# A change to a kernel

A Trainium2 kernel in Tile for eight cores. Each change is traced through the code before it is run; then its result is given, and at the end why.

## The reference

~~~python
import jax, jax.numpy as jnp
from jax import lax
import numpy as np
D_MODEL = 2048
BATCH = 1
SEQ = 512
DEPTH = 1
CONV_WIDTH = D_MODEL // 2
CONV_K = 3
HEAD_DIM = 128
ATTN_WIDTH = D_MODEL // 2
N_HEADS = ATTN_WIDTH // HEAD_DIM
D_FF = 4 * D_MODEL
BLOCK_Q = 128
EPS = 1e-6
SPLIT_SIZES = (CONV_WIDTH, CONV_WIDTH, CONV_WIDTH,
               ATTN_WIDTH, ATTN_WIDTH, ATTN_WIDTH,
               N_HEADS, D_MODEL, D_MODEL)
IN_COLS = sum(SPLIT_SIZES)
SPLIT_POINTS = tuple(int(v) for v in np.cumsum(SPLIT_SIZES)[:-1])
kernel_name = "hybrid_conv_fox_gated_block"
def rmsnorm(x, g):
    xf = x.astype(jnp.float32)
    y = xf * lax.rsqrt(jnp.mean(xf * xf, axis=-1, keepdims=True) + EPS)
    return (y * g.astype(jnp.float32)).astype(x.dtype)
def causal_dwconv(u, w):
    s = u.shape[1]
    up = jnp.pad(u, ((0, 0), (CONV_K - 1, 0), (0, 0)))
    y = w[0] * up[:, 0:s, :]
    for j in range(1, CONV_K):
        y = y + w[j] * up[:, j:j + s, :]
    return y
def forgetting_attention(q, k, v, log_f):
    b, s, h, d = q.shape
    nb = s // BLOCK_Q
    c = jnp.cumsum(log_f, axis=1).transpose(0, 2, 1)
    qh = q.transpose(0, 2, 1, 3)
    kh = k.transpose(0, 2, 1, 3)
    vh = v.transpose(0, 2, 1, 3)
    scale = float(d) ** -0.5
    q_blocks = qh.reshape(b, h, nb, BLOCK_Q, d).transpose(2, 0, 1, 3, 4)
    c_blocks = c.reshape(b, h, nb, BLOCK_Q).transpose(2, 0, 1, 3)
    k_pos = jnp.arange(s)
    def one_block(args):
        qb, cb, i = args
        logits = jnp.einsum('bhqd,bhkd->bhqk', qb, kh).astype(jnp.float32) * scale
        logits = logits + cb[..., :, None] - c[..., None, :]
        q_pos = i * BLOCK_Q + jnp.arange(BLOCK_Q)
        causal = k_pos[None, :] <= q_pos[:, None]
        logits = jnp.where(causal, logits, -jnp.inf)
        p = jax.nn.softmax(logits, axis=-1)
        return jnp.einsum('bhqk,bhkd->bhqd', p.astype(vh.dtype), vh)
    out = lax.map(one_block, (q_blocks, c_blocks, jnp.arange(nb)))
    return out.transpose(1, 0, 3, 2, 4).reshape(b, s, h * d)
def setup_float32(seed: int = 0) -> dict:
    key = jax.random.key(0)
    ks = jax.random.split(key, 14)
    nrm = jax.random.normal
    x = nrm(ks[0], (BATCH, SEQ, D_MODEL), jnp.float32)
    g_mix = 1.0 + 0.02 * nrm(ks[1], (DEPTH, D_MODEL), jnp.float32)
    w_in = nrm(ks[2], (DEPTH, D_MODEL, IN_COLS), jnp.float32) * D_MODEL ** -0.5
    b_f = 2.0 + 0.5 * nrm(ks[3], (DEPTH, N_HEADS), jnp.float32)
    b_gate = 0.02 * nrm(ks[4], (DEPTH, 2 * D_MODEL), jnp.float32)
    conv_w = nrm(ks[5], (DEPTH, CONV_K, CONV_WIDTH), jnp.float32) * CONV_K ** -0.5
    w_conv_out = nrm(ks[6], (DEPTH, CONV_WIDTH, D_MODEL), jnp.float32) * CONV_WIDTH ** -0.5
    w_attn_out = nrm(ks[7], (DEPTH, ATTN_WIDTH, D_MODEL), jnp.float32) * ATTN_WIDTH ** -0.5
    w_mix_out = nrm(ks[8], (DEPTH, D_MODEL, D_MODEL), jnp.float32) * D_MODEL ** -0.5
    g_mlp = 1.0 + 0.02 * nrm(ks[9], (DEPTH, D_MODEL), jnp.float32)
    w_ff1 = nrm(ks[10], (DEPTH, D_MODEL, D_FF), jnp.float32) * D_MODEL ** -0.5
    w_ff2 = nrm(ks[11], (DEPTH, D_FF, D_MODEL), jnp.float32) * D_FF ** -0.5
    g_final = 1.0 + 0.02 * nrm(ks[12], (D_MODEL,), jnp.float32)
    return {"x": x, "g_mix": g_mix, "w_in": w_in, "b_f": b_f, "b_gate": b_gate,
            "conv_w": conv_w, "w_conv_out": w_conv_out, "w_attn_out": w_attn_out,
            "w_mix_out": w_mix_out, "g_mlp": g_mlp, "w_ff1": w_ff1, "w_ff2": w_ff2,
            "g_final": g_final}
def reference_float32(x, g_mix, w_in, b_f, b_gate, conv_w, w_conv_out, w_attn_out,
              w_mix_out, g_mlp, w_ff1, w_ff2, g_final):
    b, s, _ = x.shape
    for l in range(DEPTH):
        h = rmsnorm(x, g_mix[l])
        z = jnp.einsum('bsd,dc->bsc', h, w_in[l])
        cb, cc, cv, q, k, v, f_logit, gate_c, gate_a = jnp.split(z, SPLIT_POINTS, axis=-1)
        conv_y = cb * causal_dwconv(cc * cv, conv_w[l])
        conv_branch = jnp.einsum('bsc,cd->bsd', conv_y, w_conv_out[l])
        log_f = jax.nn.log_sigmoid(f_logit.astype(jnp.float32) + b_f[l].astype(jnp.float32))
        attn = forgetting_attention(q.reshape(b, s, N_HEADS, HEAD_DIM),
                                    k.reshape(b, s, N_HEADS, HEAD_DIM),
                                    v.reshape(b, s, N_HEADS, HEAD_DIM), log_f)
        attn_branch = jnp.einsum('bsc,cd->bsd', attn, w_attn_out[l])
        gc = jax.nn.sigmoid(gate_c + b_gate[l, :D_MODEL])
        ga = jax.nn.sigmoid(gate_a + b_gate[l, D_MODEL:])
        merged = gc * conv_branch + ga * attn_branch
        x = x + jnp.einsum('bsd,de->bse', merged, w_mix_out[l])
        h = rmsnorm(x, g_mlp[l])
        u = jnp.square(jax.nn.relu(jnp.einsum('bsd,df->bsf', h, w_ff1[l])))
        x = x + jnp.einsum('bsf,fd->bsd', u, w_ff2[l])
    return rmsnorm(x, g_final)
_drawn_inputs = setup_float32
def setup_float32(seed=0):
    import zlib
    import numpy as np
    out = dict(_drawn_inputs(seed))
    spreads = {}
    factors = {'g_mix': 2.867, 'b_gate': 8.0, 'g_mlp': 11.716, 'g_final': 8.474}
    for name, (base, spread) in spreads.items():
        noise = np.random.default_rng([zlib.crc32(name.encode()), seed]).standard_normal(out[name].shape)
        drawn = base * np.exp(spread * noise) if base else spread * noise
        out[name] = __import__('jax').numpy.asarray(drawn.astype(out[name].dtype))
    for name, factor in factors.items():
        out[name] = (out[name] * factor).astype(out[name].dtype)
    return out
def setup_inputs():
    return {k: jnp.asarray(v).astype(jnp.bfloat16) for k, v in setup_float32(0).items()}
def reference(**inputs):
    out = reference_float32(**{k: v.astype(jnp.float32) for k, v in inputs.items()})
    return jax.tree.map(lambda v: v.astype(jnp.bfloat16), out)
~~~

## The kernel

This version passes the check below. Lines that stand in the diff are not repeated here, as marked.

~~~python
from contextlib import ExitStack
import concourse.bass as bass
from concourse import mybir
BF = mybir.dt.bfloat16
F32 = mybir.dt.float32
ACT = mybir.ActivationFunctionType
ALU = mybir.AluOpType
ET = mybir.EngineType
AX = mybir.AxisListType
C8 = ("core_a", "core_b", "hbm")
GROUPS = [list(range(8))]
D, S, KT = 2048, 512, 16
EPS = 1e-6
NEG = -1e30
NLE = "natural_log_exp_and_others"
SYNC = mybir.DependencyInfo(mybir.DependencyClass.Sync, mybir.DependencyReason.DATA)
def input_shard_spec():
    return {
        "x": (None, C8, None),
        "b_f": (None, C8),
        "conv_w": (None, None, C8),
        "w_conv_out": (None, None, C8),
        "w_attn_out": (None, None, C8),
# ... lines 24 to 30 stand in the diff
    out = outs[0]
    x = ins["x"][0]
    w_in = ins["w_in"][0].rearrange("(k p) c -> p k c", p=128)
    with (
        tc.sbuf_pool(name="const", bufs=1) as cp,
        tc.sbuf_pool(name="wts", bufs=1) as wp,
        tc.sbuf_pool(name="act", bufs=1) as ap,
        tc.sbuf_pool(name="tmp", bufs=3) as tp,
        tc.psum_pool(name="mm", bufs=1) as mmp,
        tc.psum_pool(name="att", bufs=4) as atp,
        tc.manual_schedule(engines={ET.PE, ET.Activation, ET.DVE, ET.SP}),
    ):
        banks = [mmp.tile([128, 512], F32, name=f"bank{i}") for i in range(4)]
        turn = iter(range(10**6))
        def bank():
            return banks[next(turn) % 4]
        def after(dma, ins):
            tc.add_manual_dep(dma.ins, ins.ins.name, SYNC, reason="load paced by compute")
        head = ap.tile([128, 4, 1024], BF, name="head", tag="gm0")
        xs = head[:, 0]
        vrow = cp.tile([16, 128], BF, name="vrow")
        vrow2 = cp.tile([9, 128], BF, name="vrow2")
        nc.sync.dma_start(out=xs, in_=x.rearrange("t (h c) -> (t h) c", h=2))
        nc.sync.dma_start(out=vrow[:], in_=ins["g_mix"][0].rearrange("(k p) -> k p", p=128))
        apid = nc.scalar.partition_id()
        pid = nc.sync.partition_id()
        def load_in(name, off, width, n):
            t = wp.tile([128, KT, width], BF, name=name, tag="w8" if n == 256 else "w4", bufs=2 if n == 256 else 6)
            loads.append(nc.sync.dma_start(out=t[:, :, 0:n], in_=w_in[:, :, bass.ds(pid * n + off, n)]))
            return t
        loads = []
        wgc = wp.tile([128, KT, 256], BF, name="wgc", tag="w8", bufs=2)
        for k in (0, 8):
            nc.scalar.dma_start(out=wgc[:, k:k + 4, :], in_=w_in[:, k:k + 4, bass.ds(apid * 256 + 6152, 256)])
        nc.scalar.preload_act_table_set(NLE)
        nc.sync.dma_start(out=wgc[:, 4:8, :], in_=w_in[:, 4:8, bass.ds(pid * 256 + 6152, 256)])
        bf_c = cp.tile([128, 1], BF, name="bf_c")
        gfin = cp.tile([128, 256], BF, name="gfin")
        xw = ap.tile([128, 2 * D], BF, name="xw", tag="gm1")[0:64, 0:D]
        idb = cp.tile([128, 128], BF, name="idb")
        nc.gpsimd.memset(idb[:], 0.0)
        nc.gpsimd.affine_select(out=idb[:], in_=idb[:], compare_op=ALU.not_equal, fill=1.0, base=0,
                                pattern=[[-1, 128]], channel_multiplier=1)
        idf = cp.tile([128, 128], F32, name="idf")
        onef = cp.tile([128, 128], F32, name="onef")
        upf = cp.tile([128, 128], F32, name="upf")
        maskb = cp.tile([128, 128], BF, name="maskb")
        bones = cp.tile([128, 128], F32, name="bones")
        pairs = cp.tile([128, 128], F32, name="pairs")
        zb = cp.tile([128, 512], BF, name="zb")
        epsc = cp.tile([128, 1], F32, name="epsc")
        nc.vector.memset(zb[:], 0.0)
        red2 = cp.tile([128, 64], F32, name="red2")
        nc.vector.tensor_reduce(out=red2[:], in_=idb[:].rearrange("p (t h) -> p t h", h=2), axis=AX.X, op=ALU.add)
        nc.vector.tensor_copy(pairs[:].rearrange("p (t h) -> p t h", h=2),
                              red2[:].unsqueeze(2).to_broadcast([128, 64, 2]))
        nc.vector.memset(epsc[:], EPS)
        nc.gpsimd.tensor_copy(idf[:], idb[:])
        nc.gpsimd.memset(onef[:], 1.0)
        nc.gpsimd.affine_select(out=upf[:], in_=onef[:], compare_op=ALU.is_ge, fill=0.0, base=0,
                                pattern=[[1, 128]], channel_multiplier=-1)
        nc.gpsimd.affine_select(out=maskb[:], in_=zb[:, 0:128], compare_op=ALU.is_ge, fill=NEG, base=0,
                                pattern=[[-1, 128]], channel_multiplier=1)
        def open_group(dsts):
            group = ExitStack()
            cc = group.enter_context(tc.collective(replica_groups=GROUPS, shared_outs=dsts, sems=len(dsts)))
            return group, cc, iter(cc.sems)
        def gather(grp, dst, src, pattern="R p f -> S p R f", **kw):
            _, cc, sems = grp
            s = next(sems)
            inc = cc.remote_dma_broadcast_einops(dst, src, remote_sem=s, repeat=pattern, **kw)
            cc.wait_inc(s, inc, acquire=[dst])
        def alltoall(grp, dst, src, pattern, sizes):
            _, cc, sems = grp
            s = next(sems)
            inc = cc.remote_dma_broadcast_einops(dst, src, remote_sem=s, rearrange=pattern, sizes=sizes)
            cc.wait_inc(s, inc, acquire=[dst])
        hT = ap.tile([128, 4, 8, 4, 64], BF, name="hT", tag="hx")
        KS = [[h * 8 + 2 * q + j for h in range(2) for j in range(2)] for q in range(4)]
        r1b = ap.tile([128, S], F32, name="r1b")
        r1s = ap.tile([128, S], F32, name="r1s")
        xo = ap.tile([64, 8, 256], BF, name="xo")
        g0 = open_group([hT[:, 0], hT[:, 1], hT[:, 2], hT[:, 3], r1b[:], xo[:]])
        def rstd(o, ss, n):
            t = tp.tile([128, n], F32, name="lnv", tag="lnv")
            nc.scalar.activation(out=t[:], in_=ss, func=ACT.Ln, bias=epsc[:], scale=1.0 / D)
            nc.scalar.activation(out=o, in_=t[:], func=ACT.Exp, scale=-0.5)
        vecs = cp.tile([128, 16], F32, name="vecs")
        ss1 = cp.tile([128, 1], F32, name="ss1")
        r1 = cp.tile([128, 1], F32, name="r1")
        def keep_busy(n, w=512):
            warm = bank()
            for _ in range(n):
                nc.tensor.matmul(warm[:, 0:w], lhsT=zb[:, 0:128], rhs=zb[:, 0:w], start=True, stop=True)
        keep_busy(5)
        vps = atp.tile([128, 16], BF, name="vps", tag="att")
        nc.tensor.transpose(vps[:], vrow[:], idb[0:16, 0:16])
        nc.vector.tensor_copy(vecs[:], vps[:])
        nc.scalar.activation(out=head[:, 1], in_=xs, func=ACT.Square, accum_out=ss1[:])
        evac = []
        for q in range(4):
            ps = atp.tile([128, 2, 128], BF, name="ps", tag="att")
            for j in range(2):
                nc.tensor.transpose(ps[:, j, :], xs[:, (2 * q + j) * 128:(2 * q + j + 1) * 128], idb[:])
            own = head[:, 2, q * 256:(q + 1) * 256].rearrange("p (j t) -> p j t", j=4)
            evac.append(nc.vector.tensor_tensor(
                out=own.rearrange("p (h j) t -> p h j t", h=2), in0=ps[:].rearrange("p j (t h) -> p h j t", h=2),
                in1=vecs[:].rearrange("p (h j) -> p h j", h=2)[:, :, 2 * q:2 * q + 2].unsqueeze(3).to_broadcast([128, 2, 2, 64]),
                op=ALU.mult))
            gather(g0, hT[:, q], own, "R p j t -> S p R j t")
            keep_busy(1, 256)
        rps = atp.tile([128, 1], F32, name="rps", tag="att")
        nc.tensor.matmul(rps[:], lhsT=pairs[:], rhs=ss1[:], start=True, stop=True)
        keep_busy(2)
        rstd(r1[:], rps[:], 1)
        dgr = cp.tile([128, 64], F32, name="dgr")
        nc.vector.tensor_scalar(out=dgr[:], in0=idf[:].rearrange("p (t h) -> p t h", h=2)[:, :, 0], scalar1=r1[:],
                                scalar2=None, op0=ALU.mult)
        rrow = atp.tile([128, 64], F32, name="rrow", tag="att")
        nc.tensor.matmul(rrow[:], lhsT=onef[:], rhs=dgr[:], start=True, stop=True)
        rown = cp.tile([128, 64], F32, name="rown")
        rsent = nc.scalar.copy(out=rown[:], in_=rrow[:])
        gather(g0, r1b[:].rearrange("p (r t) -> p r t", r=8), rown[:], "R p t -> S p R t")
        after(nc.sync.dma_start(out=wgc[:, 12:16, :], in_=w_in[:, 12:16, bass.ds(pid * 256 + 6152, 256)]), evac[0])
        wq = load_in("wq", 3072, 128, 128)
        after(loads[0], evac[3])
        for h in range(2):
            nc.sync.dma_start(
                out=vrow2[5 + 2 * h:7 + 2 * h, :],
                in_=ins["b_gate"][0][bass.ds(pid * 256 + h * D, 256)].rearrange("(m p) -> m p", p=128))
        nc.sync.dma_start(out=vrow2[0:2, :], in_=ins["g_mlp"][0].rearrange("(k p) -> k p", p=128))
        nc.sync.dma_start(out=vrow2[2:5, :], in_=ins["conv_w"][0])
        with nc.allow_non_contiguous_dma(reason="small"):
            nc.sync.dma_start(out=bf_c[:], in_=ins["b_f"][:, :].to_broadcast([128, 1]))
        wk = load_in("wk", 4096, 128, 128)
        after(loads[1], rsent)
        wv = load_in("wv", 5120, 130, 128)
        with nc.allow_non_contiguous_dma(reason="one column"):
            nc.sync.dma_start(out=wv[:, :, 128:129], in_=w_in[:, :, bass.ds(pid + 6144, 1)])
        nc.sync.dma_start(out=xw, in_=x)
        wcc = load_in("wcc", 1024, 128, 128)
# ... lines 172 to 200 stand in the diff
        def bcast_rows(dst, col):
            ps = atp.tile([128, 512], F32, name="bc", tag="att")
            for j in range(4):
                dg = tp.tile([128, 128], F32, name="dg", tag="dg", bufs=2)
                nc.vector.tensor_scalar(out=dg[:], in0=idf[:], scalar1=col[:, j:j + 1], scalar2=None, op0=ALU.mult)
                nc.tensor.matmul(ps[:, j * 128:(j + 1) * 128], lhsT=onef[:], rhs=dg[:], start=True, stop=True)
            nc.vector.tensor_copy(dst, ps[:])
        def proj(w, lo, t0=0, n=512, hook=(-1, None)):
            ps = bank()
            for k in range(KT):
                if k == hook[0]:
                    hook[1]()
                q, j = k // 4, k % 4
                last = nc.tensor.matmul(ps[:, 0:n], lhsT=w[:, KS[q][j], lo:lo + 128],
                                        rhs=hT[:, q, t0 // 64:(t0 + n) // 64, j, :], start=(k == 0), stop=(k == KT - 1))
            return ps, last
        gates = ap.tile([128, 4, S], F32, name="gates", tag="gu")
        def gate_out(ps, g, t0, n):
            t = tp.tile([128, S], F32, name="gt", tag="gt", bufs=2)
            nc.vector.tensor_tensor(out=t[:, 0:n], in0=ps[:, 0:n], in1=r1b[:, t0:t0 + n], op=ALU.mult)
            nc.scalar.activation(out=gates[:, g, t0:t0 + n], in_=t[:, 0:n], func=ACT.Sigmoid, bias=bgf[:, g:g + 1])
        hs = [ap.tile([128, 2, 4, S], BF, name=f"hs{i}", tag="t8", bufs=2) for i in range(2)]
        early = [bank() for m in range(2)]
        for q in range(4):
            for m in range(2):
                for j in range(4):
                    nc.tensor.matmul(early[m][:], lhsT=wgc[:, KS[q][j], m * 128:(m + 1) * 128], rhs=hT[:, q, :, j, :],
                                     start=(q + j == 0), stop=(q + j == 6))
            nc.vector.tensor_copy(hs[q // 2][:, q % 2].rearrange("p j (r t) -> p r j t", r=8), hT[:, q])
        qT = ap.tile([128, S], BF, name="qT")
        kT = ap.tile([128, S], BF, name="kT")
        ps, _ = proj(wq, 0)
        v2 = atp.tile([128, 9], BF, name="v2", tag="att")
        nc.tensor.transpose(v2[:], vrow2[:], idb[0:9, 0:9])
        nc.vector.tensor_copy(vec2[:], v2[:])
        nc.vector.tensor_copy(bff[:], bf_c[:])
        for m in range(2):
            gate_out(early[m], m, 0, 512)
        nc.scalar.preload_act_table_set(NLE)
        nc.vector.tensor_tensor(out=qT[:], in0=ps[:], in1=r1b[:], op=ALU.mult)
        nc.vector.tensor_tensor(out=r1s[:], in0=r1b[:], in1=r1b[:], op=ALU.mult)
        ps, _ = proj(wk, 0)
        nc.vector.tensor_tensor(out=kT[:], in0=ps[:], in1=r1b[:], op=ALU.mult)
        r1c = cp.tile([128, 4], F32, name="r1c")
        rcp = atp.tile([128, 4], F32, name="rcp", tag="att")
        for b in range(4):
            nc.tensor.matmul(rcp[:, b:b + 1], lhsT=r1b[:, b * 128:(b + 1) * 128], rhs=idf[:, 0:1], start=True, stop=True)
        nc.vector.tensor_copy(r1c[:], rcp[:])
        v = ap.tile([128, 4, 128], BF, name="v")
        fl = cp.tile([128, 4], F32, name="fl")
        for b in range(4):
            ps = bank()
            for k in range(KT):
                q, j = k // 4, k % 4
                nc.tensor.matmul(ps[:, 0:129], lhsT=hs[q // 2][:, q % 2, j, b * 128:(b + 1) * 128], rhs=wv[:, KS[q][j], 0:129],
                                 start=(k == 0), stop=(k == KT - 1))
            nc.vector.tensor_scalar(out=fl[:, b:b + 1], in0=ps[:, 128:129], scalar1=r1c[:, b:b + 1], scalar2=bff[:],
                                    op0=ALU.mult, op1=ALU.add)
            nc.vector.tensor_scalar(out=v[:, b, :], in0=ps[:, 0:128], scalar1=r1c[:, b:b + 1], scalar2=None, op0=ALU.mult)
        ga_all = [ap.tile([128, 8, 512], BF, name=f"ga_all{h}", tag=f"gm{h}") for h in range(2)]
        mg_all = [ap.tile([128, 8, 512], BF, name=f"mg_all{h}", tag="t8", bufs=2) for h in range(2)]
        mg = [ap.tile([128, 512], BF, name=f"mg{h}") for h in range(2)]
        h2 = [ap.tile([128, 512], BF, name=f"h2{h}") for h in range(2)]
        x2t = ap.tile([128, 4, 256], BF, name="x2t")
        x2r = ap.tile([128, 4, 256], BF, name="x2r")
        g1 = open_group([ga_all[0][:], ga_all[1][:]])
        nabs = cp.tile([128, 4], F32, name="nabs")
        nc.vector.scalar_tensor_tensor(out=nabs[:], in0=fl[:], scalar=-1.0, in1=fl[:], op0=ALU.mult, op1=ALU.min)
        ef = cp.tile([128, 4], F32, name="ef")
        nc.scalar.activation(out=ef[:], in_=nabs[:], func=ACT.Exp)
        lf = cp.tile([128, 4], F32, name="lf")
        nc.scalar.activation(out=lf[:], in_=ef[:], func=ACT.Ln, bias=1.0)
        logf = cp.tile([128, 4], F32, name="logf")
        nc.vector.scalar_tensor_tensor(out=logf[:], in0=fl[:], scalar=0.0, in1=lf[:], op0=ALU.min, op1=ALU.subtract)
        pref = cp.tile([128, 4], F32, name="pref")
        nc.vector.memset(pref[:, 0:1], 0.0)
        for j in range(1, 4):
            nc.vector.tensor_tensor(out=pref[:, j:j + 1], in0=pref[:, j - 1:j], in1=logf[:, j - 1:j], op=ALU.add)
        ca = [ap.tile([128, 2, 256], BF, name=f"ca{h}") for h in range(2)]
        ncb = ap.tile([128, S], F32, name="ncb")
        scale = float(128) ** -0.5
        def scores(bs):
            mid = []
            for b in bs:
                w = 128 * (b + 1)
                sp = atp.tile([128, 512], F32, name="sp", tag="att")
                nc.tensor.matmul(sp[:, 0:w], lhsT=qT[:, b * 128:(b + 1) * 128], rhs=kT[:, 0:w], start=True, stop=False)
                nc.tensor.matmul(sp[:, b * 128:w], lhsT=idb[:], rhs=maskb[:], start=False, stop=True)
                lg = tp.tile([128, 512], F32, name="lg", tag="lg", bufs=2)
                nc.vector.scalar_tensor_tensor(out=lg[:, 0:w], in0=sp[:, 0:w], scalar=scale, in1=ncb[:, 0:w],
                                               op0=ALU.mult, op1=ALU.add)
                nmx = tp.tile([128, 1], F32, name="nmx", tag="nmx")
                nc.vector.tensor_reduce(out=nmx[:], in_=lg[:, 0:w], axis=AX.X, op=ALU.max, negate=True)
                pe = tp.tile([128, 512], F32, name="pe", tag="pe", bufs=2)
                sm = tp.tile([128, 1], F32, name="sm", tag="sm")
                nc.scalar.activation(out=pe[:, 0:w], in_=lg[:, 0:w], func=ACT.Exp, bias=nmx[:], accum_out=sm[:])
                mid.append((w, pe, sm))
            out = []
            for w, pe, sm in mid:
                rs = tp.tile([128, 1], F32, name="rs", tag="rs")
                nc.vector.reciprocal(out=rs[:], in_=sm[:])
                pb = tp.tile([128, 512], BF, name="pb", tag="pb", bufs=2)
                nc.vector.tensor_scalar(out=pb[:, 0:w], in0=pe[:, 0:w], scalar1=rs[:], scalar2=None, op0=ALU.mult)
                out.append(pb)
            return out
        def weigh_t(b, pb):
            pt = atp.tile([128, 4, 128], BF, name="pt", tag="att")
            for j in range(b + 1):
                nc.tensor.transpose(pt[:, j, :], pb[:, j * 128:(j + 1) * 128], idb[:])
            pts = tp.tile([128, 4, 128], BF, name="pts", tag="pts", bufs=2)
            nc.vector.tensor_copy(pts[:, 0:b + 1, :], pt[:, 0:b + 1, :])
            return pts
        def weigh_v(b, pts):
            op = atp.tile([128, 512], F32, name="op", tag="att")
            for j in range(b + 1):
                last = nc.tensor.matmul(op[:, 0:128], lhsT=v[:, j, :], rhs=pts[:, j, :], start=(j == 0), stop=(j == b))
            nc.scalar.copy(out=ca[b // 2][:, 1, (b % 2) * 128:(b % 2 + 1) * 128], in_=op[:, 0:128])
            return last
        negc = cp.tile([128, 4], F32, name="negc")
        def running_sum():
            cps = atp.tile([128, 512], F32, name="cps", tag="att")
            nc.tensor.matmul(cps[:, 0:4], lhsT=upf[:], rhs=logf[:], start=True, stop=False)
            nc.tensor.matmul(cps[:, 0:4], lhsT=onef[:], rhs=pref[:], start=False, stop=True)
            nc.vector.tensor_scalar(out=negc[:], in0=cps[:, 0:4], scalar1=-1.0, scalar2=None, op0=ALU.mult)
        pcc, _ = proj(wcc, 0, hook=(10, running_sum))
        tcc = tp.tile([128, S], F32, name="tcc", tag="gt", bufs=2)
        bcast_rows(ncb[:], negc)
        pb0, pb1 = scores((0, 1))
        nc.vector.tensor_tensor(out=tcc[:], in0=pcc[:], in1=r1s[:], op=ALU.mult)
        u = ap.tile([128, S + 2], F32, name="u")
        nc.vector.memset(u[:, 0:2], 0.0)
        y = ap.tile([128, S], F32, name="y")
        pcv, _ = proj(wcv, 0)
        p0 = weigh_t(0, pb0)
        p1 = weigh_t(1, pb1)
        pb2, pb3 = scores((2, 3))
        nc.vector.tensor_tensor(out=u[:, 2:S + 2], in0=pcv[:], in1=tcc[:], op=ALU.mult)
        nc.vector.tensor_scalar(out=y[:], in0=u[:, 0:S], scalar1=convf[:, 0:1], scalar2=None, op0=ALU.mult)
        for j in (1, 2):
            nc.vector.scalar_tensor_tensor(out=y[:], in0=u[:, j:S + j], scalar=convf[:, j:j + 1], in1=y[:],
                                           op0=ALU.mult, op1=ALU.add)
        nc.vector.tensor_tensor(out=y[:], in0=y[:], in1=r1b[:], op=ALU.mult)
        pcb, _ = proj(wcb, 0)
        weigh_v(0, p0)
        weigh_v(1, p1)
        p2 = weigh_t(2, pb2)
        p3 = weigh_t(3, pb3)
        for h in range(2):
            nc.vector.tensor_tensor(out=ca[h][:, 0, :], in0=pcb[:, h * 256:(h + 1) * 256],
                                    in1=y[:, h * 256:(h + 1) * 256], op=ALU.mult)
        gather(g1, ga_all[0][:], ca[0][:].rearrange("p a t -> p (a t)"))
        ga0, _ = proj(wga, 0)
        weigh_v(2, p2)
        lpv = weigh_v(3, p3)
        pick = cp.tile([8, 128], BF, name="pick")
        nc.vector.tensor_copy(pick[:].rearrange("c (d t) -> c d t", d=8), idb[0:8, 0:8].unsqueeze(2).to_broadcast([8, 8, 16]))
        gps = atp.tile([128, 256], F32, name="gps", tag="att")
        nc.tensor.matmul(gps[:], lhsT=pick[:], rhs=grow[:], start=True, stop=True)
        nc.vector.tensor_copy(gfin[:], gps[:])
        gather(g1, ga_all[1][:], ca[1][:].rearrange("p a t -> p (a t)"))
        gate_out(ga0, 2, 0, 512)
# ... lines 362 to 369 stand in the diff
        for h in range(2):
            for m in range(2):
                br = []
                for a, w in ((0, wco), (1, wao)):
                    ps = bank()
                    for k in range(8):
                        last = nc.tensor.matmul(ps[:, 0:256], lhsT=w[:, k, m * 128:(m + 1) * 128],
                                                rhs=ga_all[h][:, k, a * 256:(a + 1) * 256], start=(k == 0), stop=(k == 7))
                    t = tp.tile([128, 256], F32, name="brt", tag="s1", bufs=5)
                    nc.vector.tensor_tensor(out=t[:], in0=ps[:, 0:256], in1=gates[:, 2 * a + m, h * 256:(h + 1) * 256],
                                            op=ALU.mult)
# ... lines 381 to 387 stand in the diff
                ps = bank()
                for i in range(4):
                    nc.tensor.matmul(ps[:, i * 64:(i + 1) * 64], lhsT=xo[:, 4 * h + i, m * 128:(m + 1) * 128],
                                     rhs=idb[0:64, 0:64], start=(i == 0), stop=False)
                for k in range(KT):
                    last = nc.tensor.matmul(ps[:, 0:256], lhsT=wmx[:, k, m * 128:(m + 1) * 128],
                                            rhs=mg_all[h][:, k // 2, (k % 2) * 256:(k % 2 + 1) * 256],
                                            start=False, stop=(k == KT - 1))
                fed = nc.vector.tensor_scalar(out=h2[h][:, m * 256:(m + 1) * 256], in0=ps[:, 0:256], scalar1=gmf[:, m:m + 1],
                                        scalar2=None, op0=ALU.mult)
                xb = tp.tile([128, 256], BF, name="xb", tag="xb", bufs=4)
                nc.scalar.copy(out=xb[:], in_=ps[:, 0:256])
# ... lines 400 to 406 stand in the diff
                for i in range(2):
                    nc.tensor.transpose(pt[:, i, :], xb[:, i * 128:(i + 1) * 128], idb[:])
# ... lines 409 to 485 stand in the diff
        def norm(b, grp):
            yg, s3 = y3s[b], s3s[b]
            pss3 = atp.tile([128, 8], F32, name="pss3", tag="att")
            nc.tensor.matmul(pss3[:, 0:1], lhsT=bones[:], rhs=s3[:], start=True, stop=True)
            r3 = tp.tile([128, 1], F32, name="r3", tag="r3")
            rstd(r3[:], pss3[:, 0:1], 1)
            fin = ap.tile([128, 256], BF, name=f"fin{b}")
# ... lines 493 to 523 stand in the diff
~~~

## The check

Each version is built for the chip and then run in the instruction-level simulator with its race detector on. The run must end, and the outputs must be finite and agree with the reference within bounds. A version can fail by a data race, a semaphore race, a deadlock, NaN or inf, wrong values, a read of memory that it has not written, or a refusal by the build. The simulator fills memory that was never written with NaN and refuses most reads of bytes that still belong to an earlier tile. Tile gives a tile its slot at its first write; tiles of one tag take their slots in the order in which the code first writes them, while other ready work may be reordered; a deadlock over slots is found when the kernel is built.

## Change 1, to the kernel above

~~~diff
--- before.py
+++ after.py
@@ -24,7 +24,6 @@
         "w_mix_out": (None, None, C8),
         "g_mlp": (None, C8),
         "w_ff1": (None, None, C8),
-        "w_ff2": (None, C8, None),
     }
 def kernel(tc, ins, outs):
     nc = tc.nc
@@ -172,29 +171,28 @@
         wcv = load_in("wcv", 2048, 128, 128)
         wcb = load_in("wcb", 0, 128, 128)
         wga = load_in("wga", 8200, 256, 256)
-        wco = wp.tile([128, 8, 256], BF, name="wco")
-        nc.sync.dma_start(out=wco[:], in_=ins["w_conv_out"][0].rearrange("(k p) c -> p k c", p=128))
-        wao = wp.tile([128, 8, 256], BF, name="wao")
-        nc.sync.dma_start(out=wao[:], in_=ins["w_attn_out"][0].rearrange("(k p) c -> p k c", p=128))
-        wmx = wp.tile([128, 16, 256], BF, name="wmx")
-        nc.sync.dma_start(out=wmx[:], in_=ins["w_mix_out"][0].rearrange("(k p) c -> p k c", p=128))
+        wbr = wp.tile([128, 32, 256], BF, name="wbr", tag="wbr")
+        wco, wao, wmx = wbr[:, 0:8], wbr[:, 8:16], wbr[:, 16:32]
+        nc.sync.dma_start(out=wco, in_=ins["w_conv_out"][0].rearrange("(k p) c -> p k c", p=128))
+        nc.sync.dma_start(out=wao, in_=ins["w_attn_out"][0].rearrange("(k p) c -> p k c", p=128))
+        nc.sync.dma_start(out=wmx, in_=ins["w_mix_out"][0].rearrange("(k p) c -> p k c", p=128))
         grow = cp.tile([8, 256], BF, name="grow")
         nc.sync.dma_start(out=grow[:], in_=ins["g_final"][:].rearrange("(c f) -> c f", c=8))
-        wf1 = wp.tile([128, 2, 16, 512], BF, name="wf1")
-        wf1s = ins["w_ff1"][0].rearrange("(k p) (a c) -> p a k c", p=128, a=2)
-        def load_f1(a, i, n):
-            return nc.sync.dma_start(out=wf1[:, a, i:i + n, :], in_=wf1s[:, a, i:i + n, :])
+        gown = cp.tile([128, 256], BF, name="gown")
+        nc.sync.dma_start(out=gown[:], in_=ins["g_final"][bass.ds(pid * 256, 256)].unsqueeze(0).to_broadcast([128, 256]))
+        wf1 = [wp.tile([128, 16, 256], BF, name=f"wf1_{a}", tag="f1", bufs=4) for a in range(4)]
+        wf1s = ins["w_ff1"][0].rearrange("(k p) (a c) -> p a k c", p=128, a=4)
+        def load_f1(i):
+            a, k = i // 2, i % 2 * 8
+            return nc.sync.dma_start(out=wf1[a][:, k:k + 8, :], in_=wf1s[:, a, k:k + 8, :])
         for i in range(3):
-            load_f1(0, 4 * i, 4)
+            load_f1(i)
         alltoall(g0, xo[:], xw, "R t (S f) -> S t R f", dict(S=8, R=8))
         g0[0].close()
         red = cp.tile([128, 16], F32, name="red")
         nc.vector.tensor_reduce(out=red[:], in_=idf[:].rearrange("p (c t) -> p t c", c=8), axis=AX.X, op=ALU.add)
         nc.vector.tensor_copy(bones[:].rearrange("p (c t) -> p c t", c=8),
                               red[:].unsqueeze(1).to_broadcast([128, 8, 16]))
-        wide = cp.tile([128, 240], BF, name="wide")
-        nc.vector.memset(wide[:], 0.0)
-        nc.vector.tensor_copy(wide[:, 112:128], red[:])
         bff = cp.tile([128, 1], F32, name="bff")
         vec2 = cp.tile([128, 9], F32, name="vec2")
         gmf, convf, bgf = vec2[:, 0:2], vec2[:, 2:5], vec2[:, 5:9]
@@ -362,8 +360,8 @@
         ga1, _ = proj(wga, 128)
         gate_out(ga1, 3, 0, 512)
         nc.scalar.preload_act_table_set(NLE)
-        after(load_f1(0, 12, 4), lpv)
-        after(load_f1(1, 0, 4), lpv)
+        after(load_f1(3), lpv)
+        after(load_f1(4), lpv)
         g1[0].close()
         x2_t = ap.tile([128, 2, 8, 512], BF, name="x2_t", tag="hx")
         g2 = open_group([mg_all[0][:], mg_all[1][:], x2_t[:, 0], x2_t[:, 1], x2r[:]])
@@ -381,7 +379,7 @@
                     br.append(t)
                 last = nc.vector.tensor_tensor(out=mg[h][:, m * 256:(m + 1) * 256], in0=br[0][:], in1=br[1][:], op=ALU.add)
             gather(g2, mg_all[h][:], mg[h][:])
-            after(load_f1(1, 4 + 4 * h, 4), last)
+            after(load_f1(5 + h), last)
         xbs = []
         for h in range(2):
             for m in range(2):
@@ -400,7 +398,7 @@
                 xbs.append((h, m, xb))
             gather(g2, x2_t[:, h], h2[h][:])
             if h == 0:
-                after(load_f1(1, 12, 4), fed)
+                after(load_f1(7), fed)
         def residual_rows():
             for h, m, xb in xbs:
                 pt = atp.tile([128, 2, 128], BF, name="x2p", tag="att")
@@ -409,77 +407,105 @@
                 nc.vector.tensor_copy(x2t[:, 2 * h:2 * h + 2, m * 128:(m + 1) * 128], pt[:])
             alltoall(g2, x2r[:], x2t[:], "R (S t) b f -> S (R t) b f", dict(S=8, R=8, t=16))
             g2[0].close()
-        uT = ap.tile([128, 8, S], BF, name="uT", tag="gu")
-        def up(h, hooks={}):
-            for f in range(8):
-                if f in hooks:
-                    hooks[f]()
-                ps = bank()
-                for k in range(KT):
-                    last = nc.tensor.matmul(ps[:, 0:256], lhsT=wf1[:, f // 4, k, (f % 4) * 128:(f % 4 + 1) * 128],
-                                            rhs=x2_t[:, h, k // 2, (k % 2) * 256:(k % 2 + 1) * 256],
-                                            start=(k == 0), stop=(k == KT - 1))
-                t = tp.tile([128, 256], F32, name="rl", tag="s1", bufs=5)
-                nc.scalar.activation(out=t[:], in_=ps[:, 0:256], func=ACT.Relu)
-                nc.vector.tensor_tensor(out=uT[:, f, h * 256:(h + 1) * 256], in0=t[:], in1=t[:], op=ALU.mult)
-            return last
-        po = [ap.tile([128, 2, D], BF, name=f"po{h}", tag=f"gm{h}") for h in range(2)]
+        uT = ap.tile([128, 4, 8, 128], BF, name="uT", tag="gu")
+        def up(f, h):
+            ps = bank()
+            for k in range(KT):
+                nc.tensor.matmul(ps[:, 0:256], lhsT=wf1[f // 2][:, k, (f % 2) * 128:(f % 2 + 1) * 128],
+                                 rhs=x2_t[:, h, k // 2, (k % 2) * 256:(k % 2 + 1) * 256],
+                                 start=(k == 0), stop=(k == KT - 1))
+            t = tp.tile([128, 2, 128], F32, name="rl", tag="s1", bufs=5)
+            nc.scalar.activation(out=t[:].rearrange("p b t -> p (b t)"), in_=ps[:, 0:256], func=ACT.Relu)
+            nc.vector.tensor_tensor(out=uT[:, 2 * h:2 * h + 2, f, :], in0=t[:], in1=t[:], op=ALU.mult)
+        wf2s = ins["w_ff2"][0].rearrange("(k p) c -> p k c", p=128)
+        wf2, wf2c = [], []
+        for i in range(4):
+            t = wp.tile([128, 1, D], BF, name=f"wf2_{i}", tag="w4", bufs=6)
+            d = nc.sync.dma_start(out=t[:], in_=wf2s[:, bass.ds(pid * 8 + i, 1), :])
+            if i == 0:
+                after(d, fed)
+            wf2.append(t[:, 0, :])
+        for i in range(2):
+            t = wp.tile([128, 2, D], BF, name=f"wf2_{4 + i}", tag="w8", bufs=2)
+            nc.sync.dma_start(out=t[:], in_=wf2s[:, bass.ds(pid * 8 + 4 + 2 * i, 2), :])
+            wf2 += [t[:, 0, :], t[:, 1, :]]
+        def load_columns(a):
+            t = wp.tile([128, 16, 256], BF, name=f"wf2c_{a}", tag="f1", bufs=4)
+            for k in (0, 8):
+                nc.sync.dma_start(out=t[:, k:k + 8, :], in_=wf2s[:, 16 * a + k:16 * a + k + 8, bass.ds(pid * 256, 256)])
+            wf2c.append(t)
+        ss = cp.tile([128, 4], F32, name="ss")
+        r2 = cp.tile([128, 4], F32, name="r2")
+        ssp = cp.tile([128, 1], F32, name="ssp")
+        ssg = cp.tile([128, 8], F32, name="ssg")
+        r2c = cp.tile([128, 1], F32, name="r2c")
+        def inverse(o, i):
+            n = o.shape[1]
+            t = tp.tile([128, 4], F32, name="ms", tag="ms")
+            nc.vector.tensor_scalar(out=t[:, 0:n], in0=i, scalar1=1.0 / D, scalar2=EPS, op0=ALU.mult, op1=ALU.add)
+            nc.vector.reciprocal(out=o, in_=t[:, 0:n])
+        def squares(o, i):
+            sq = tp.tile([128, 256], F32, name="sq", tag="s1", bufs=5)
+            nc.scalar.activation(out=sq[:], in_=i, func=ACT.Square, accum_out=o)
+        def mlp_scale():
+            pss = atp.tile([128, 8], F32, name="pss", tag="att")
+            nc.tensor.matmul(pss[:, 0:4], lhsT=bones[:], rhs=ss[:], start=True, stop=True)
+            inverse(r2[:], pss[:, 0:4])
+            sc = cp.tile([128, 1], F32, name="sc")
+            nc.vector.tensor_reduce(out=sc[:], in_=ssg[:], axis=AX.X, op=ALU.add)
+            inverse(r2c[:], sc[:])
         lo = [ap.tile([128, 2, D], BF, name=f"lo{h}", tag="t8", bufs=2) for h in range(2)]
         pr = [lo[h][:, 0].rearrange("p (r f) -> p r f", r=8) for h in range(2)]
         fall = [lo[h][:, 1] for h in range(2)]
-        def down(b, grp, pieces, hooks={}):
+        ut3 = wp.tile([128, 8, 8, 128], BF, name="ut3", tag="wbr")
+        steps = [(f, h) for h in range(2) for f in range(4)] + [(f, h) for a in (2, 3) for h in range(2) for f in (2 * a, 2 * a + 1)]
+        for i, (f, h) in enumerate(steps):
+            if i == 1:
+                residual_rows()
+                g3 = open_group([ssg[:], ut3[:], pr[0], pr[1], fall[0]])
+            up(f, h)
+            if i == 4:
+                squares(ssp[:], x2t[:, 3, :])
+                gather(g3, ssg[:].unsqueeze(2), ssp[:], "R p f -> S p R f")
+            if i == 7:
+                for b in range(4):
+                    squares(ss[:, b:b + 1], x2r[:, b, :])
+            if i == 10:
+                mlp_scale()
+            if i in (5, 7, 11, 15):
+                load_columns(len(wf2c))
+        gather(g3, ut3[:], uT[:, 3], "R p f t -> S p R f t")
+        po = [ap.tile([128, 2, D], BF, name=f"po{h}", tag=f"gm{h}") for h in range(2)]
+        hi = ap.tile([128, 4 * D], BF, name="hi", tag="hx")
+        pr.append(hi[:, 0:D].rearrange("p (r f) -> p r f", r=8))
+        fall.append(hi[:, D:2 * D])
+        last_in = hi[:, 2 * D:3 * D].rearrange("p (r f) -> p r f", r=8)
+        sg = cp.tile([128, 8], F32, name="sg")
+        last_out = po[1][:, 1]
+        def down(b, grp, hooks={}):
             p = po[b // 2][:, b % 2]
             for c in range(4):
                 if c in hooks:
                     hooks[c]()
-                halves = 2 if pieces == 4 and c == 3 else 1
-                w = 512 // halves
-                for i in range(halves):
-                    ps = bank()
-                    lo, hi = c * 512 + i * w, c * 512 + (i + 1) * w
-                    for f in range(8):
-                        nc.tensor.matmul(ps[:, 0:w], lhsT=uT[:, f, b * 128:(b + 1) * 128], rhs=wf2[f][:, lo:hi],
-                                         start=(f == 0), stop=(f == 7))
-                    if (c + i) % 2:
-                        nc.scalar.copy(out=p[:, lo:hi], in_=ps[:, 0:w])
-                    else:
-                        nc.vector.tensor_copy(p[:, lo:hi], ps[:, 0:w])
-                if pieces == 4:
-                    alltoall(grp, pr[b][:, c * 512:(c + 1) * 512], p[:, c * 512:(c + 1) * 512],
-                             "R (S t) f -> S (R t) f", dict(S=8, R=8, t=16))
-            if pieces == 1:
-                alltoall(grp, pr[b], p, "R (S t) f -> S (R t) f", dict(S=8, R=8, t=16))
-            if not pieces:
-                alltoall(grp, pr[b], p.rearrange("p (c f) -> p c f", c=8), "R (S t) c f -> S (c t) R f",
-                         dict(S=8, R=8, t=16))
-        ss = cp.tile([128, 4], F32, name="ss")
-        r2 = cp.tile([128, 4], F32, name="r2")
-        def mlp_squares():
-            for b in range(4):
-                sq2 = tp.tile([128, 256], F32, name="sq2", tag="s1", bufs=5)
-                nc.scalar.activation(out=sq2[:], in_=x2r[:, b, :], func=ACT.Square, accum_out=ss[:, b:b + 1])
-        def mlp_scale():
-            pss = atp.tile([128, 8], F32, name="pss", tag="att")
-            nc.tensor.matmul(pss[:, 0:4], lhsT=bones[:], rhs=ss[:], start=True, stop=True)
-            t = tp.tile([128, 4], F32, name="ms", tag="ms")
-            nc.vector.tensor_scalar(out=t[:], in0=pss[:, 0:4], scalar1=1.0 / D, scalar2=EPS, op0=ALU.mult, op1=ALU.add)
-            nc.vector.reciprocal(out=r2[:], in_=t[:])
+                ps = bank()
+                for f in range(8):
+                    nc.tensor.matmul(ps[:], lhsT=uT[:, b, f, :], rhs=wf2[f][:, c * 512:(c + 1) * 512],
+                                     start=(f == 0), stop=(f == 7))
+                if c % 2:
+                    nc.scalar.copy(out=p[:, c * 512:(c + 1) * 512], in_=ps[:])
+                else:
+                    nc.vector.tensor_copy(p[:, c * 512:(c + 1) * 512], ps[:])
+            alltoall(grp, pr[b], p.rearrange("p (c f) -> p c f", c=8), "R (S t) c f -> S (c t) R f",
+                     dict(S=8, R=8, t=16))
         y3s, s3s = {}, {}
         def total(b):
-            if b >= 2:
-                pa = atp.tile([128, 256], F32, name="pa", tag="att")
-                for c in range(8):
-                    nc.tensor.matmul(pa[:], lhsT=wide[:, 112 - 16 * c:240 - 16 * c],
-                                     rhs=pr[b][:, c * 256:(c + 1) * 256], start=(c == 0), stop=(c == 7))
-            else:
-                pa = tp.tile([128, 256], F32, name="pa", tag="s1", bufs=5)
-                nc.vector.tensor_reduce(out=pa[:], in_=pr[b].rearrange("p r f -> p f r"), axis=AX.X, op=ALU.add)
+            pa = tp.tile([128, 256], F32, name="pa", tag="s1", bufs=5)
+            nc.vector.tensor_reduce(out=pa[:], in_=pr[b].rearrange("p r f -> p f r"), axis=AX.X, op=ALU.add)
             y3 = tp.tile([128, 256], F32, name="y3", tag="s1", bufs=5)
             nc.vector.scalar_tensor_tensor(out=y3[:], in0=pa[:], scalar=r2[:, b:b + 1], in1=x2r[:, b, :],
                                            op0=ALU.mult, op1=ALU.add)
             s3 = tp.tile([128, 1], F32, name="s3", tag="s3")
-            sq3 = tp.tile([128, 256], F32, name="sq3", tag="s1", bufs=5)
-            nc.scalar.activation(out=sq3[:], in_=y3[:], func=ACT.Square, accum_out=s3[:])
+            squares(s3[:], y3[:])
             yg = tp.tile([128, 256], F32, name="yg", tag="yg", bufs=2)
             nc.vector.tensor_tensor(out=yg[:], in0=y3[:], in1=gfin[:], op=ALU.mult)
             y3s[b], s3s[b] = yg, s3
@@ -493,31 +519,39 @@
             nc.vector.tensor_scalar(out=fin[:], in0=yg[:], scalar1=r3[:], scalar2=None, op0=ALU.mult)
             gather(grp, fall[b], fin[:], "R (c t) f -> S (R t) (c f)", sizes=dict(R=8, c=8, t=16))
             nc.sync.dma_start(out=out[0, b * 128:(b + 1) * 128, :], in_=fall[b])
-        wf2 = []
-        wf2s = ins["w_ff2"][0].rearrange("(k p) c -> p k c", p=128)
-        for i in range(4):
-            t = wp.tile([128, 1, D], BF, name=f"wf2_{i}", tag="w4", bufs=6)
-            d = nc.sync.dma_start(out=t[:], in_=wf2s[:, i:i + 1, :])
-            if i == 0:
-                after(d, fed)
-            wf2.append(t[:, 0, :])
+        down(0, g3)
+        down(1, g3, {2: lambda: total(0)})
+        g3[0].close()
+        g4 = open_group([pr[2], fall[1], fall[2], last_in[0:64], sg[:], last_in[64:128]])
+        norm(0, g3)
+        down(2, g4, {2: lambda: total(1)})
+        ps = bank()
+        for k in range(64):
+            if k == 8:
+                norm(1, g4)
+            if k == 24:
+                total(2)
+            if k == 48:
+                norm(2, g4)
+            nc.tensor.matmul(ps[:, 0:256], lhsT=ut3[:, k // 8, k % 8, :], rhs=wf2c[k // 16][:, k % 16, :],
+                             start=(k == 0), stop=(k == 63))
+        y3 = tp.tile([128, 256], F32, name="y3", tag="s1", bufs=5)
+        nc.vector.scalar_tensor_tensor(out=y3[:], in0=ps[:, 0:256], scalar=r2c[:], in1=x2t[:, 3, :],
+                                       op0=ALU.mult, op1=ALU.add)
+        mine = hi[:, 3 * D:3 * D + 256]
+        s3p = cp.tile([128, 1], F32, name="s3p")
+        squares(s3p[:], y3[:])
+        nc.vector.tensor_tensor(out=mine, in0=y3[:], in1=gown[:], op=ALU.mult)
+        gather(g4, last_in[0:64], mine[0:64], "R p f -> S p R f")
+        gather(g4, sg[:].unsqueeze(2), s3p[:], "R p f -> S p R f")
+        gather(g4, last_in[64:128], mine[64:128], "R p f -> S p R f")
+        s3 = tp.tile([128, 1], F32, name="s3", tag="s3")
+        nc.vector.tensor_reduce(out=s3[:], in_=sg[:], axis=AX.X, op=ALU.add)
+        r3 = tp.tile([128, 1], F32, name="r3", tag="r3")
+        rstd(r3[:], s3[:], 1)
         for i in range(2):
-            t = wp.tile([128, 2, D], BF, name=f"wf2_{4 + i}", tag="w8", bufs=2)
-            nc.sync.dma_start(out=t[:], in_=wf2s[:, 4 + 2 * i:6 + 2 * i, :])
-            wf2 += [t[:, 0, :], t[:, 1, :]]
-        up(0, {1: residual_rows})
-        g3 = open_group([pr[0], pr[1], fall[0]])
-        mlp_squares()
-        up(1, {2: mlp_scale})
-        hi = ap.tile([128, 2, 2, D], BF, name="hi", tag="hx")
-        pr += [hi[:, 0, h] for h in range(2)]
-        fall += [hi[:, 1, h] for h in range(2)]
-        down(0, g3, 0)
-        down(1, g3, 0, {1: lambda: total(0), 3: lambda: norm(0, g3)})
-        g3[0].close()
-        g4 = open_group([pr[2], *(pr[3][:, c * 512:(c + 1) * 512] for c in range(4)), fall[1], fall[2], fall[3]])
-        down(2, g4, 1, {1: lambda: total(1), 3: lambda: norm(1, g4)})
-        down(3, g4, 4, {2: lambda: total(2), 3: lambda: norm(2, g4)})
-        total(3)
-        norm(3, g4)
+            rows = slice(64 * i, 64 * i + 64)
+            nc.vector.tensor_scalar(out=last_out[rows].rearrange("p (r f) -> p r f", r=8), in0=last_in[rows],
+                                    scalar1=r3[rows], scalar2=None, op0=ALU.mult)
+            nc.sync.dma_start(out=out[0, 384 + 64 * i:448 + 64 * i, :], in_=last_out[rows])
         g4[0].close()
~~~

### Trace

1. Hunks in diff order.
 - `w_ff2` leaves the shard spec, so each core gets all 8192 rows.
 - `wco`, `wao`, `wmx` become slices of `wbr` (tag `wbr`). `gown` is new. `wf1` becomes four tiles of tag `f1`, loaded by `load_f1(i)` with i = 0..7. `wide` goes.
 - The paced loads are renumbered 3, 4, 5+h and 7.
 - `uT` becomes [128,4,8,128]. `up(f, h)` handles one tile. `wf2` loads move up. `load_columns` writes `wf2c` into `f1`. `ut3` takes tag `wbr`, and `ssg`, `ssp`, `r2c` are new. Group `g3` grows to five outputs.
 - `hi` (tag `hx`) is recut, `down` handles blocks 0 to 2, and `total` loses its PE branch.
 - Block 3 is computed by columns, with `mine`, `sg` and `last_in`. `norm(0, g3)` now follows `g3[0].close()`.

2. Sharding. `w_in` is indexed globally with `pid * n + off`, and `w_ff2` now gets the same form. `wf2s` is [128,64,2048]. Core r owns FF columns 1024r to 1024r+1023, which are row tiles 8r to 8r+7. The loads take `pid * 8 + i` for i=0..3, then pairs at `pid*8+4` and `pid*8+6`. This gives eight entries in order, as `wf2[f]` expects.

3. `f1` coverage. With `a, k = i // 2, i % 2 * 8`, calls 0, 1, 2, 3, 4, 5, 6, 7 cover both halves of four tiles. Call 7 is issued at mix h=0, before any `up`. `wf1[f // 2]` with column `(f % 2) * 128` selects FF column f*128. Each tile is 16·256·2 = 8192 bytes, so the four equal the old 32768. Every byte read has a named writer.

4. Can `load_columns` deadlock on slots? `steps` is (0..3,h0), (0..3,h1), then (4,0),(5,0),(4,1),(5,1), then (6,0),(7,0),(6,1),(7,1).
 - `wf1[0]` is last read at i=5, (1,1), and the first load follows `up` there.
 - `wf1[1]` ends at i=7, `wf1[2]` at i=11, `wf1[3]` at i=15, matching `if i in (5, 7, 11, 15)`.
 SP therefore waits only for matmuls already traced. Those need loads and gathers traced earlier, `load_f1(7)` included. No cycle appears.

5. Other slot rings.
 - `w4`: six input tiles precede four `wf2` tiles of 4096 bytes, against 4160 for `wv`.
 - `w8`: `wgc` and `wga` finish before the mix, then come two tiles of 8192 bytes.
 - `wbr`: 32·256·2 = 16384 bytes, and `ut3` is 8·8·128·2 = 16384. Its predecessor ends with the mix matmuls, traced before `g3` opens.
 - `gu`: `gates` is 4·512·4 = 8192, and `uT` is 4·8·128·2 = 8192.
 - `hx`: `hi` is 4·2048·2 = 16384, as before, and is written after the last `up`.
 - `t8` and `gm` keep their order.
 - `yg` has two buffers; `total(2)` at k=24 needs the first, released by `norm(0, g3)` earlier. The fourth `s3` needs block 0's, read by the same norm.
 All close. `gown` adds 512 bytes, while `wide` removes 480 and the fourth `fin` another 512.

6. `up` arithmetic. PSUM columns are 256 tokens of half h. `t` is [128,2,128], and the output `uT[:, 2 * h:2 * h + 2, f, :]` has the same shape, so blocks 2h and 2h+1 receive their own tokens. `down` reads `uT[:, b, f, :]` as [FF 128, token 128]. The indices agree.

7. The RMS scales. `x2t` is complete after `residual_rows()` at i=1; `squares(ssp[:], x2t[:, 3, :])` comes at i=4. Each core sums its own 256 columns, the gather places eight partial sums in `ssg`, and `mlp_scale` reduces them into the block 3 token total. `inverse` computes 1/(mean+EPS), the square of the rstd, right for a squared ReLU on unscaled input. `ss` is filled at i=7, before its matmul at i=10. `inverse` reads one PSUM operand on DVE, which is legal.

8. Is block 3's long contraction ordered correctly? `ut3[:, R, f, t]` receives core R's tile f, so k = 8R+f; `wf2c[k // 16][:, k % 16, :]` is row tile k for this core's columns. `start` is set only at k=0. The norms inserted at 8, 24 and 48 use `atp` tiles and call no `bank()`. The Trainium skill's PSUM page says `first_mm` clears bits in its own bank only, so this group's partial sum survives. The result is [token, 256 own columns], matching `x2t[:, 3, :]`, `r2c` and `gown`.

9. Final stage. `sg` collects eight sums per token, reduced into `s3` and passed to `rstd`. `last_in[p, r, f]` is column 256r+f, and output rows are 384+p. Scaling after the gather multiplies the same factors, with one more bf16 rounding. `last_out = po[1][:, 1]` is the half that `down(2)` never uses. The slices of `hi`, 0..D, D..2D, 2D..3D and 3D..3D+256, are disjoint. Row slices start at 0 and 64 on every operand, so the quadrants agree.

10. `total` for b=2. `down` now always uses `"R (S t) c f -> S (c t) R f"`, giving `pr[2]` the [128,8,256] layout that blocks 0 and 1 had. The DVE reduction over `r` is therefore right, and no reader of `wide` remains in the printed lines.

11. Semaphore order. `g3` lists ssg, ut3, pr0, pr1, fall0; the calls are ssp, ut3, `down(0)`, `down(1)`, `norm(0)`. `g4` lists pr2, fall1, fall2, low rows, sg, high rows; calls follow that order, so five and six semaphores match.

12. Does `norm(0, g3)` after `g3[0].close()` break the fifth semaphore? Its gather calls `cc.remote_dma_broadcast_einops` on an exited context, after `g4` opened. If exit returns semaphores to a pool, `g4` could share the one for `fall[0]`; a builder check could also object. The printed lines do not show what exit does, and the Trainium skill does not say. The iterator still yields its fifth entry, and `fall[0]` was declared at opening. This stays an open risk, not a shown fault.

13. The one-element gathers, `ssg[:].unsqueeze(2)` and `sg[:].unsqueeze(2)`, move 4-byte runs. The Trainium skill's DMA page makes short runs slow, not illegal. A builder contiguity check remains conceivable.

14. Weighing. Indices, slots, layouts and scales all close. The riskiest new access is the block 3 contraction reading `ut3`; `cc.wait_inc(s, inc, acquire=[dst])` in `gather` closes it. Use of `g3` after its close is the largest residue, as a build refusal or a semaphore race. The forecast is a pass, with moderate confidence.

Verdict before the run: it passes the check (chance of passing: 62 in 100).

### Result

The version passed the check.

## Why change 1 passed

A near version produced NaN or inf:

~~~text
concourse.bass_interp.WorkerFailure: Worker process crashed during simulation: 4 (exit code 1), 6 (exit code 1), 8 (exit code 1)
Worker 4 raised bass_rust.NonfiniteError: hi_1259 has 1 nan elements, 0.006056201550387597%
(The other workers' errors are in this exception's `raised`, and on stderr.)
~~~

From that version to this one:

~~~diff
--- before.py
+++ after.py
@@ -480,5 +480,6 @@
         pr.append(hi[:, 0:D].rearrange("p (r f) -> p r f", r=8))
         fall.append(hi[:, D:2 * D])
-        last_in = hi[:, 2 * D:2 * D + 8 * 258].rearrange("p (r f) -> p r f", r=8)
+        last_in = hi[:, 2 * D:3 * D].rearrange("p (r f) -> p r f", r=8)
+        sg = cp.tile([128, 8], F32, name="sg")
         last_out = po[1][:, 1]
         def down(b, grp, hooks={}):
@@ -522,5 +523,5 @@
         down(1, g3, {2: lambda: total(0)})
         g3[0].close()
-        g4 = open_group([pr[2], fall[1], fall[2], last_in[0:64], last_in[64:128]])
+        g4 = open_group([pr[2], fall[1], fall[2], last_in[0:64], sg[:], last_in[64:128]])
         norm(0, g3)
         down(2, g4, {2: lambda: total(1)})
@@ -538,19 +539,18 @@
         nc.vector.scalar_tensor_tensor(out=y3[:], in0=ps[:, 0:256], scalar=r2c[:], in1=x2t[:, 3, :],
                                        op0=ALU.mult, op1=ALU.add)
-        mine = hi[:, 3 * D + 512:3 * D + 770]
-        squares(mine[:, 256:258].bitcast(F32), y3[:])
-        nc.vector.tensor_tensor(out=mine[:, 0:256], in0=y3[:], in1=gown[:], op=ALU.mult)
-        for i in range(2):
-            gather(g4, last_in[64 * i:64 * i + 64], mine[64 * i:64 * i + 64], "R p f -> S p R f")
+        mine = hi[:, 3 * D:3 * D + 256]
+        s3p = cp.tile([128, 1], F32, name="s3p")
+        squares(s3p[:], y3[:])
+        nc.vector.tensor_tensor(out=mine, in0=y3[:], in1=gown[:], op=ALU.mult)
+        gather(g4, last_in[0:64], mine[0:64], "R p f -> S p R f")
+        gather(g4, sg[:].unsqueeze(2), s3p[:], "R p f -> S p R f")
+        gather(g4, last_in[64:128], mine[64:128], "R p f -> S p R f")
+        s3 = tp.tile([128, 1], F32, name="s3", tag="s3")
+        nc.vector.tensor_reduce(out=s3[:], in_=sg[:], axis=AX.X, op=ALU.add)
+        r3 = tp.tile([128, 1], F32, name="r3", tag="r3")
+        rstd(r3[:], s3[:], 1)
         for i in range(2):
             rows = slice(64 * i, 64 * i + 64)
-            s3 = tp.tile([128, 1], F32, name="s3", tag="s3")
-            nc.vector.tensor_reduce(out=s3[rows], in_=last_in[rows, :, 256:258].bitcast(F32).rearrange("p r o -> p o r"),
-                                    axis=AX.X, op=ALU.add)
-            t = tp.tile([128, 1], F32, name="lnv", tag="lnv")
-            nc.scalar.activation(out=t[rows], in_=s3[rows], func=ACT.Ln, bias=epsc[rows], scale=1.0 / D)
-            r3 = tp.tile([128, 1], F32, name="r3", tag="r3")
-            nc.scalar.activation(out=r3[rows], in_=t[rows], func=ACT.Exp, scale=-0.5)
-            nc.vector.tensor_scalar(out=last_out[rows].rearrange("p (r f) -> p r f", r=8), in0=last_in[rows, :, 0:256],
+            nc.vector.tensor_scalar(out=last_out[rows].rearrange("p (r f) -> p r f", r=8), in0=last_in[rows],
                                     scalar1=r3[rows], scalar2=None, op0=ALU.mult)
             nc.sync.dma_start(out=out[0, 384 + 64 * i:448 + 64 * i, :], in_=last_out[rows])
~~~

The place most easily broken is how block 3's float32 sums of squares travel. Here they have their own F32 tile: `s3p = cp.tile([128, 1], F32, name="s3p")` and `gather(g4, sg[:].unsqueeze(2), s3p[:], "R p f -> S p R f")`, into `sg`, also F32, so every view is float32.

The near version wrote the sum into the bf16 tile, `squares(mine[:, 256:258].bitcast(F32), y3[:])`, and sent `mine[64 * i:64 * i + 64]` as bf16. The low half of a finite float32 is arbitrary bits; read as bf16 its exponent can be all ones with a nonzero mantissa.

The message fits: one NaN at 0.0060562% means 16512 elements, and 64 rows × 258 columns is 16512. The gathered half `last_in`, 64 × 8 × 258 = 132096 elements, does not fit. The NaN was therefore likely met in one core's piece of the push; the message names only `hi_1259`. About one low half in 256 is a NaN pattern, so 64 give roughly 0.25 per piece, which suits a single hit.

The rule, that bits are judged in the dtype of the view, comes from the message and this code. A same-dtype byte copy would likely keep the float32 value on a chip; not run.

The trace in hindsight. The forecast was right. Step 9 reached the deciding place, "`sg` collects eight sums per token", but never asked in which dtype the sums travel, and that is what divides the two versions; steps 2 to 8 closed the other index and slot risks.

Step 8 is false in "The norms inserted at 8, 24 and 48 use `atp` tiles": norms stand at k == 8 and k == 48, while k == 24 is `total(2)`, which now uses `tp` tiles only. None calls `bank()`, so its conclusion stands.

The result settles two doubts: step 12's gather through `g3` after `g3[0].close()`, and step 13's one-element gathers. Both were accepted by the build and simulator. Step 12 rested on unprinted builder behaviour.

To carry over. When a change packs a float32 value into a bf16 buffer by bitcast and sends the buffer as bf16, check that no step judges the low halves as numbers; a separate float32 tile and gather avoids it.
